# A change to a kernel

A Trainium2 kernel in Tile. Each change is traced through the code before it is run; then its result is given, and at the end why.

## The inputs

From the reference program:

~~~python
D_MODEL = 1024
BATCH = 1
SEQ = 1024
DEPTH = 2
CHUNK = 64
Q_BLOCK = 128
N_MIXERS = 2
N_HEADS = 16
HEAD_DIM = 64
D_ATT = N_HEADS * HEAD_DIM
SSM_GROUP = 16
D_SSM = D_MODEL
N_GROUPS = D_SSM // SSM_GROUP
STATE = 64
_FF_RAW = -(-8 * D_MODEL // 3)
D_FF = -(-_FF_RAW // 256) * 256
N_FOX = (DEPTH + 1) // 2
N_S5 = DEPTH // 2
EPS = 1e-6
DT_MIN = 1e-3
DT_MAX = 1e-1
kernel_name = 'hybrid_fox_s5_sandwich_trunk'
~~~

The reference program's inputs, by name, type and shape:

~~~text
x: float32 [1, 1024, 1024]
fox_w_in: float32 [1, 1024, 4112]
fox_b_f: float32 [1, 16]
fox_q_gain: float32 [1, 64]
fox_k_gain: float32 [1, 64]
fox_w_out: float32 [1, 1024, 1024]
s5_w_in: float32 [1, 1024, 1024]
s5_log_dt: float32 [1, 64]
s5_lam_re: float32 [1, 64, 64]
s5_lam_im: float32 [1, 64, 64]
s5_b_re: float32 [1, 64, 64, 16]
s5_b_im: float32 [1, 64, 64, 16]
s5_c_re: float32 [1, 64, 16, 64]
s5_c_im: float32 [1, 64, 16, 64]
s5_d: float32 [1, 1024]
s5_w_glu: float32 [1, 1024, 1024]
s5_w_out: float32 [1, 1024, 1024]
mix_pre_gain: float32 [2, 1024]
mix_post_gain: float32 [2, 1024]
ffn_pre_gain: float32 [2, 1024]
ffn_post_gain: float32 [2, 1024]
ffn_w_gate: float32 [2, 1024, 2816]
ffn_w_up: float32 [2, 1024, 2816]
ffn_w_down: float32 [2, 2816, 1024]
~~~

## The kernel

This version passes the check below. Parts that the changes do not touch are left out, as marked.

~~~python
import math
from contextlib import ExitStack, nullcontext
import concourse.bass as bass
import concourse.tile as tile
from concourse import mybir
from concourse.masks import make_identity
from concourse._compat import with_exitstack
F32 = mybir.dt.float32
F32R = mybir.dt.float32r
AF = mybir.ActivationFunctionType
ALU = mybir.AluOpType
P = 128
D = 1024
NT = 8
NH = 16
HD = 64
FF = 2816
NF = FF // P
EPS = 1e-6
NEG = -1e30
NPG = 35
LNEXP = 'natural_log_exp_and_others'
MAGIC = 1.5 * 2.0 ** 23
PROJ = (0, 1)
GP = 0
LAG = 6
AX = 1.0
PTB = (2,)
PVB = (3,)
def f32(ap):
    return ap.bitcast(F32)
class Rings:
    def __init__(self, tc, pool, n):
        self.pool, self.n, self.uid, self.r = pool, n, 0, {}
    def set(self, **rings):
        for k, v in rings.items():
            self.r[k] = [list(v), 0]
    def __call__(self, ring, shape=(P, D), dt=F32):
        r = self.r[ring]
        pg = r[0][r[1] % len(r[0])]
        r[1] += 1
        self.uid += 1
        return self.pool.tile(list(shape), dt, tag=f"p{pg}", name=f"{ring}_{self.uid}")
class Half:
    def __init__(self, parts, hf):
        self.t, self.c = parts, slice(hf * 512, hf * 512 + 512)
    def __getitem__(self, i):
        return self.t[i[1] // 4][:, i[1] % 4, self.c]
def weave(*streams):
    st = [[g, 0.0, max(t, 1e-6)] for g, t in streams]
    while st:
        s = min(st, key=lambda e: e[1] / e[2])
        try:
            s[1] += next(s[0])
        except StopIteration:
            st.remove(s)
def run(g):
    for _ in g:
        pass
def chain(*gs):
    for g in gs:
        yield from g
class Trunk:
    def __init__(self, ctx, tc, A, out):
        self.tc, self.nc, self.A, self.out = tc, tc.nc, A, out
        nc = self.nc
        mk = lambda name, bufs, **k: ctx.enter_context(tc.tile_pool(name=name, bufs=bufs, **k))
        self.cst = mk("cst", 1)
        self.hp = mk("hp", 4)
        self.pp = mk("pp", 1)
        self.sm = mk("sm", 4)
        self.ps = mk("ps", 1, space=bass.MemoryType.PSUM).tile([P, 8 * 512], F32, name="ps")
        self.nS, self.slots = 0, (0, 2)
        self.dr = mk("dr", 1, space=bass.MemoryType.DRAM)
        self.uid = 0
        self.R = Rings(tc, self.pp, NPG)
        self.R.set(raw=[0, 1, 2], wh=[3, 4], wl=[5, 6])
        self.B = {}
        c = self.cst
        self.ident = c.tile([P, P], F32, name="ident")
        make_identity(nc, self.ident)
        self.eps = c.tile([P, 1], F32, name="eps")
        nc.vector.memset(self.eps, EPS)
        self.one = c.tile([P, 1], F32, name="one")
        nc.vector.memset(self.one, 1.0)
        self.lsub, self.proj = nc.vector, PROJ
        self.W, self.loaded, self.cut, self.taken, self.done = [], [], [], 0, {None}
    def nm(self, s):
        self.uid += 1
        return f"{s}{self.uid}"
    def S(self, name, shape=(P, D)):
        self.nS += 1
        return self.bank(self.slots[self.nS % len(self.slots)], 2, shape)
    def bank(self, i, n, shape):
        m = 1
        for x in shape[1:]:
            m *= x
        ps = self.ps[:, i * 512:i * 512 + m]
        if len(shape) == 3:
            ps = ps.rearrange("p (a b) -> p a b", b=shape[2])
        elif len(shape) == 4:
            ps = ps.rearrange("p (a b c) -> p a b c", b=shape[2], c=shape[3])
        return ps
    def pb(self, ring, shape=(P, 512)):
        r = self.B.setdefault(ring, [0])
        bank = ring[r[0] % len(ring)]
        r[0] += 1
        return self.bank(4 + bank, 1, shape)
    def small(self, name, shape=(P, 1)):
        return self.sm.tile(list(shape), F32, tag=name, name=self.nm(name))
    def dram(self, name, shape):
        return self.dr.tile(list(shape), F32, tag=name, name=name)
    def bcast(self, v, n, parts=P):
        return bass.AP(tensor=v.tensor, offset=v.offset, ap=[[0, parts], [1, n]])
    def plan(self, *items):
        self.W += items
    def _load(self, i):
        if i < len(self.W) and i == len(self.loaded) and self.W[i][3] in self.done:
            src, shape = self.W[i][:2]
            raw = self.R("raw", shape)
            self.nc.sync.dma_start(raw, src)
            self.loaded.append(raw)
    def _cut(self, i):
        if i < len(self.W) and i == len(self.cut) and self.W[i][4] in self.done:
            self._load(i)
            src, shape, rings = self.W[i][:3]
            raw = self.loaded[i]
            if callable(rings):
                self.cut.append(rings(raw))
            else:
                h, l = self.R(rings[0], shape, F32R), self.R(rings[1], shape, F32R)
                self.split(h, l, raw)
                self.cut.append((h, l))
            self._load(i + 1)
            self._load(i + 2)
    def split(self, h, l, src):
        self.nc.scalar.copy(h, src)
        self.lsub.tensor_sub(l, src, f32(h))
    def take(self, ahead=1):
        i = self.taken
        self.taken += 1
        for j in range(i, i + 1 + ahead):
            self._cut(j)
        return self.cut[i]
    def cols(self, W, col):
        return (W[:, col:col + P].rearrange("(k p) n -> p k n", p=P), (P, 8, P), ("wh", "wl"), None, None)
    def rows(self, W, row, rings):
        return (W[row:row + P, :], (P, D), rings, None, None)
    def mm3(self, ps, lh, ll, rh, rl, start, stop):
        mm = self.nc.tensor.matmul
        mm(ps, lh, rh, start=start, stop=False)
        mm(ps, lh, rl, start=False, stop=False)
        mm(ps, ll, rh, start=False, stop=stop)
    def fm(self, ps, w, hT, half, step=4):
        wh, wl = w
        h, l = hT[half]
        for k in range(8):
            self.mm3(ps, wh[:, k, :], wl[:, k, :], h[:, k, :], l[:, k, :], k == 0, k == 7)
            if k % step == step - 1:
                yield 0.65 * step
    def new_hT(self):
        return [tuple(self.hp.tile([P, 8, 512], F32R, tag="H", name=self.nm("hT")) for _ in range(2))
                for _ in range(2)]
    def rstd(self, src, junk, cuts=1, out=None):
        nc = self.nc
        V = nc.vector
        ss, n = self.small("ss"), D // cuts
        for i in range(cuts):
            s = slice(i * n, i * n + n)
            part = self.small("sp") if i else ss
            nc.scalar.activation(junk[:, s], src[:, s], AF.Square, accum_out=part)
            if i:
                V.tensor_add(ss, ss, part)
        rt = self.small("rt")
        self.sqrt = nc.scalar.activation(rt, ss, AF.Sqrt, bias=self.eps, scale=1.0 / D)
        v, t, rr = self.small("vv"), self.small("tt"), self.small("rr") if out is None else out
        V.tensor_scalar(v, ss, -0.5 / D, -0.5 * EPS, op0=ALU.mult, op1=ALU.add)
        V.reciprocal(rr, rt)
        V.scalar_tensor_tensor(t, rr, v, rr, op0=ALU.mult, op1=ALU.mult)
        V.scalar_tensor_tensor(rr, t, 1.5, rr, op0=ALU.add, op1=ALU.mult)
        return rr
    def norm(self, src, gain, out, pool=False):
        nc = self.nc
        rr = self.rstd(src, out)
        if pool:
            nc.gpsimd.tensor_mul(out, src, gain)
            self.poolop = nc.gpsimd.tensor_scalar(out, out, rr, 1.0, op0=ALU.mult, op1=ALU.mult)
        else:
            nc.vector.scalar_tensor_tensor(out, src, rr, gain, op0=ALU.mult, op1=ALU.mult)
    def to_fm(self, xn, hl, banks):
        nc = self.nc
        for k0 in (0, 4):
            ps = self.pb(banks, (P, 4, P))
            for k in range(4):
                nc.tensor.transpose(ps[:, k, :], xn[:, (k0 + k) * P:(k0 + k + 1) * P], self.ident)
            h, l = hl(k0)
            nc.scalar.copy(h, ps)
            nc.vector.tensor_sub(l, ps, f32(h))
    def hT_dst(self, hT, tb):
        h, l = hT[tb // 4]
        c = (tb % 4) * P
        return lambda k0: (h[:, k0:k0 + 4, c:c + P], l[:, k0:k0 + 4, c:c + P])
    def gain(self, ring, v):
        g = self.R(ring)
        self.nc.sync.dma_start(g, self.bcast(v, D))
        return g
    def fox_setup(self):
        nc, A, c = self.nc, self.A, self.cst
        self.bones = c.tile([P, P], F32R, name="bones")
        nc.vector.memset(f32(self.bones), 0.0)
        for i in range(2):
            nc.vector.memset(f32(self.bones[i * 64:i * 64 + 64, i * 64:i * 64 + 64]), 1.0)
        self.cmask = c.tile([P, P], F32, name="cmask")
        nc.gpsimd.memset(self.cmask, 0.0)
        nc.gpsimd.affine_select(out=self.cmask, in_=self.cmask, compare_op=ALU.is_ge, fill=NEG, base=0,
                                pattern=[[-1, P]], channel_multiplier=1)
        self.gcol = []
        for nm_, s in (("fox_q_gain", HD ** -0.5), ("fox_k_gain", 1.0)):
            t = c.tile([P, 1], F32, name=nm_ + "c")
# ... lines 220 to 225 left out
        self.bf = c.tile([NH, 1], F32, name="bf")
# ... lines 227 to 230 left out
        nc.sync.dma_start(raw, A["fox_w_in"][0][:, 4 * D:4 * D + NH].rearrange("(k p) n -> p k n", p=P))
        nc.gpsimd.memset(f32(self.wf[:, :, NH:32]), 0.0)
        nc.gpsimd.tensor_copy(self.wf[:, :, 0:NH], raw)
        nc.gpsimd.tensor_sub(self.wf[:, :, 32:48], raw, f32(self.wf[:, :, 0:NH]))
        self.negc = self.dram("negc", [NH, D])
    def forget_logits(self, hT):
        nc, R = self.nc, self.R
        wfs = self.wf
        z, t1, ones = (R("fg", (NH, D)) for _ in range(3))
        nc.gpsimd.memset(ones, 1.0)
        for hf in range(2):
            ps = self.pb(self.proj)
# ... lines 243 to 253 left out
    def forget_sum(self):
        nc = self.nc
        z, t1, ones = self.fgt
        nc.scalar.activation(t1, z, AF.Abs)
        nc.scalar.activation(t1, t1, AF.Exp, scale=-1.0)
        nc.scalar.activation(t1, t1, AF.Ln, bias=self.one[0:NH])
        nc.vector.tensor_scalar_mul(z, z, -1.0)
        nc.vector.scalar_tensor_tensor(t1, z, 0.0, t1, op0=ALU.max, op1=ALU.add)
        nc.vector.tensor_tensor_scan(z, ones, t1, 0.0, op0=ALU.mult, op1=ALU.add)
        nc.sync.dma_start(self.negc, z)
    def qk_proj(self, w, hT, hf, st):
        nc = self.nc
        if "p" not in st:
            st["p"] = [self.R(f"p{i}", dt=F32R) for i in st["pages"]]
        ps = self.pb(self.proj)
        yield from self.fm(ps, w, hT, hf)
        X, Y = st[hf] = self.R("pt", (P, 2, 512)), self.R("pt", (P, 2, 512), F32R)
        nc.scalar.activation(X[:, 0], ps, AF.Square)
        nc.vector.tensor_copy(X[:, 1], ps)
        nc.scalar.copy(Y[:, 0], X[:, 0])
        nc.vector.tensor_sub(Y[:, 1], X[:, 0], f32(Y[:, 0]))
    def qk_norm(self, which, hf, st):
        nc = self.nc
        X, Y = st[hf]
# ... lines 278 to 288 left out
        for i in range(2):
# ... lines 290 to 293 left out
            if which:
                nc.gpsimd.tensor_copy(h2, f32(h))
                h2 = st["p"][2][r, s]
            nc.vector.tensor_sub(h2, qs[r], f32(h))
        yield 0.45
    def v_proj(self, w, hT, res, between):
# ... lines 300 to 303 left out
        def tr(hf):
            p2 = self.pb(self.proj, (P, 4, 2, HD))
            for i in range(4):
                tb = hf * 4 + i
                nc.tensor.transpose(p2[:, i].rearrange("p a b -> p (a b)"), vf[:, tb * P:tb * P + P], self.ident)
            nc.scalar.copy(vt[hf][:, :, :, 0:HD], p2)
            nc.vector.tensor_sub(vt[hf][:, :, :, HD:P], p2, f32(vt[hf][:, :, :, 0:HD]))
        for hf in range(2):
# ... lines 312 to 314 left out
            if hf:
                tr(0)
                yield 0.5
            else:
                yield from between
        tr(1)
        yield 0.5
    def qkv(self, hT, res, hp):
        v = []
        q = dict(pages=[9, 11] if hp == 0 else self.qkp[0])
        k = dict(pages=[7, 8, 10] if hp == 0 else self.qkp[1])
        self.qkp = [q["pages"][0], k["pages"][0]], ([12, 13, 14] if hp == 0 else self.qkp[2]), [q["pages"][1]] + k["pages"][1:]
        if hp == 0:
            self.lsub = self.nc.gpsimd
            with self.tc.issue_after(self.poolop.ins):
                wq, wk = self.take(), self.take(0)
# ... lines 331 to 343 left out
            yield from self.qk_norm(0, 1, q)
        else:
            wk = self.take()
            yield from self.qk_proj(wk, hT, 0, k)
# ... lines 348 to 354 left out
            yield from self.qk_norm(0, 0, q)
        last = self.qk_norm(0, 1, q) if hp else self.qk_norm(1, 1, k)
        yield from self.v_proj(wv, hT, v, last)
        res.update(q=q["p"], k=k["p"], v=v)
    def gate(self, hp, o, hT, og_d):
        nc = self.nc
        w = self.take()
        sg = self.R("pt")
        og = self.R("pt" if hp < 7 else "ogk", (P, 8, P))
        for hf in range(2):
            ps = self.pb(self.proj)
# ... lines 366 to 371 left out
        if hp < 7:
            nc.sync.dma_start(og_d[hp * P:hp * P + P, :], og.rearrange("p a b -> p (a b)"))
        else:
            self.lastk = og
        self.done.add(f"og{hp}" if hp < 7 else "og")
    def attend(self, c, o):
        nc = self.nc
        units = [(h, qb) for h in range(NH) for qb in range(8)]
        An, pt, Pt, pv = {}, {}, {}, {}
        def load_bias(h):
            An[h] = self.R("An")
            nc.sync.dma_start(An[h], self.bcast(self.negc[h:h + 1, :], D))
        def scores(h, qb):
# ... lines 385 to 401 left out
            nc.vector.reciprocal(ri, rs)
            nc.gpsimd.tensor_scalar(p[:, :nk], p[:, :nk], ri, 1.0, op0=ALU.mult, op1=ALU.mult)
        def transposes(h, qb):
            j, qq = qb // 2, qb % 2
# ... lines 406 to 418 left out
        def values(h, j):
# ... lines 420 to 429 left out
            for n, (kb, i) in enumerate(seq):
                lo = P if kb == last else 0
                nc.tensor.matmul(out[:, lo:], vt[kb // 4][:, kb % 4, h2, :], t[kb // 4][i][:, kb % 4, lo:],
                                 start=(n == 0), stop=(n == len(seq) - 1))
# ... lines 434 to 456 left out
    def fox(self, hT, og_d, begin, outr):
# ... lines 458 to 464 left out
        def until(hp):
            while held and held[0][1] <= hp:
                yield held[0][0]
                held.clear()
                for x in att:
                    held.append(x)
                    break
        for hp in range(8):
            if hp == 7:
                a, f, b = self.qkp
                pages = f + [15, 16, 29, 33] + a + b + [17, 18, 19, 20]
                self.R.set(woh=pages[0::2], wol=pages[1::2], **outr)
            fill = [self.pre_out(4)] if hp == 7 else [self.qkv(hT, c[hp + 1], hp + 1)]
            if hp:
                fill.insert(GP, self.gate(hp - 1, o, hT, og_d))
            weave((until(hp), 28.5 * AX), (chain(*fill), 34.0 * (hp < 7) + 10.4 * (hp > 0)))
        run(self.gate(7, o, hT, og_d))
    def pre_out(self, n):
        self.wo_pre = []
        for _ in range(n):
            self.wo_pre.append(self.take())
            yield 2.0
    def out_proj(self, xload, gpost, gpre, x_d):
# ... lines 488 to 494 left out
        def after(tb, ps):
            x, y = R("x"), R("y")
            nc.sync.dma_start(x, xload(tb))
            self.norm(ps, g1, y)
            nc.vector.tensor_add(x, x, y)
            nc.sync.dma_start(x_d[:, tb, :], x)
            y = R("y")
            self.norm(x, g2, y)
            return y
        pend = []
        for tb in range(8):
            sh, sl = act if tb == 0 else self.take()
            ps = self.S("pso")
            for k in range(8):
# ... lines 509 to 517 left out
    def ffn_plan(self, i, sizes, extra=()):
        A = self.A
# ... lines 520 to 536 left out
    def ffn(self, parts, hT, finish, beside=iter(()), extra=0):
# ... lines 538 to 555 left out
        def down(fs, g, pi):
            w = [self.take() for f in fs]
            n = len(fs)
            for tb in range(8):
# ... lines 560 to 562 left out
                for nh in range(2):
# ... lines 564 to 567 left out
                    if pi == 0:
                        nc.scalar.copy(m[tb][:, c], ps)
                    else:
                        nc.vector.tensor_add(m[tb][:, c], m[tb][:, c], ps)
                if pi == len(parts) - 1:
# ... lines 573 to 586 left out
    def exp(self, x, out, tmp):
        V = self.nc.vector
# ... lines 589 to 602 left out
        V.scalar_tensor_tensor(q, q, 1.0, e, op0=ALU.add, op1=ALU.mult)
        V.scalar_tensor_tensor(out, x, -87.3, q, op0=ALU.is_ge, op1=ALU.mult)
    def s5_small(self):
        nc, A, c, R = self.nc, self.A, self.cst, self.R
        V = nc.vector
# ... lines 608 to 610 left out
        def tmp2():
            cnt[0] += 1
            return rw[:, cnt[0] - 1, 0:2]
# ... lines 614 to 626 left out
        def tmp():
            used[0] += 1
            return w[:, used[0] - 1]
        L = [tmp() for _ in range(4)]
# ... lines 631 to 638 left out
        m8 = self.m8 = c.tile([P, 32], F32, name="m8")
# ... lines 640 to 642 left out
        hpi = c.tile([P, 1], F32, name="hpi")
        V.memset(hpi, math.pi / 2)
        ang, n, r, sn, cs = (w[:, 8 + 3 * i:11 + 3 * i] for i in range(5))
        used[0] = 23
        for i, k in enumerate((1.0, 8.0, 128.0)):
# ... lines 648 to 655 left out
        ts(r, r, 3.1415925, -3.1415925, op0=ALU.min, op1=ALU.max)
        nc.scalar.activation(sn, r, AF.Sin)
        nc.scalar.activation(cs, r, AF.Abs)
        nc.scalar.activation(cs, cs, AF.Sin, bias=hpi, scale=-1.0)
# ... lines 660 to 669 left out
            V.memset(X[:, 0, 0], 1.0)
            V.memset(X[:, 1, 0], 0.0)
        tt(Pre[:, 1], mag, cs[:, 0], op=ALU.mult)
        tt(Pim[:, 1], mag, sn[:, 0], op=ALU.mult)
        for X, i in ((R1, 1), (R2, 2)):
            V.tensor_copy(X[:, 0, 1], cs[:, i])
            V.tensor_copy(X[:, 1, 1], sn[:, i])
        kk = R("s5t2", (P, 2, 16, 32))
        def powers(X, top):
            n = 1
            while n < top:
                c_ = min(n, top - n)
                self.cmul(X[:, 0, n + 1:n + 1 + c_], X[:, 1, n + 1:n + 1 + c_], X[:, 0, 1:1 + c_], X[:, 1, 1:1 + c_],
                          X[:, 0, n:n + 1].to_broadcast([P, c_, 32]), X[:, 1, n:n + 1].to_broadcast([P, c_, 32]),
                          kk[:, 0, :c_], kk[:, 1, :c_])
                n += c_
        powers(pw, 8)
        powers(R1, 15)
        powers(R2, 7)
        z = self.z = c.tile([P, 2, 32], F32, name="z5")
        u1, u2, u3, nre = tmp(), tmp(), tmp(), tmp()
        ar, ai = Pre[:, 1], Pim[:, 1]
        tt(u1, lre, lre, op=ALU.mult)
        tt(u2, lim, lim, op=ALU.mult)
        tt(u1, u1, u2, op=ALU.add)
        V.reciprocal(u1, u1)
        V.tensor_scalar_add(nre, ar, -1.0)
        for o, (a1, b1, a2, b2), op in ((0, (nre, lre, ai, lim), ALU.add), (1, (ai, lre, nre, lim), ALU.subtract)):
            tt(u2, a1, b1, op=ALU.mult)
            tt(u3, a2, b2, op=ALU.mult)
            tt(u2, u2, u3, op=op)
            tt(z[:, o], u2, u1, op=ALU.mult)
        self.pw, self.R1, self.R2 = pw, R1, R2
    def cmul(self, ore, oim, xr, xi, yr, yi, k1, k2):
        tt = self.nc.vector.tensor_tensor
        tt(k1, xr, yr, op=ALU.mult)
        tt(k2, xi, yi, op=ALU.mult)
        tt(ore, k1, k2, op=ALU.subtract)
        tt(k1, xr, yi, op=ALU.mult)
        tt(k2, xi, yr, op=ALU.mult)
        tt(oim, k1, k2, op=ALU.add)
    def s5_params(self):
        nc, A, R = self.nc, self.A, self.R
        for _ in range(2):
            yield
        self.s5_small()
        yield
        braw, kk = R("s5w0", (P, 2, 32, 16)), R("s5w1", (P, 2, 32, 16))
        for i, k in enumerate(("s5_b_re", "s5_b_im")):
            nc.sync.dma_start(braw[:, i], A[k][0].rearrange("(a b) p c -> (b p) a c", b=2))
        nc.vector.tensor_scalar_mul(braw[:, 1], braw[:, 1], -1.0)
        self.bb = R("bb", (P, 2, 32, 16))
        zr, zi = (self.z[:, i, :, None].to_broadcast([P, 32, 16]) for i in range(2))
        self.cmul(self.bb[:, 0], self.bb[:, 1], braw[:, 0], braw[:, 1], zr, zi, kk[:, 0], kk[:, 1])
        yield
        craw = [R(f"s5w{i}", (P, 8, 2, HD)) for i in range(2)]
        for i, k in enumerate(("s5_c_re", "s5_c_im")):
            for d in range(2):
                nc.sync.dma_start(craw[i][:, :, d], A[k][0].rearrange("(t g) c p -> (g c) t p", g=8))
        self.cc = R("cc", (P, 2, 32, 16))
        for i in range(2):
            ps = self.S("psC", (P, 8, P))
            for t in range(8):
                nc.tensor.transpose(ps[:, t], craw[i][:, t].rearrange("p d s -> p (d s)"), self.ident)
            for d in range(2):
                r = slice(d * 64, d * 64 + 64)
                nc.scalar.copy(self.cc[r, i].rearrange("p (t a) c -> p t a c", t=8),
                               ps[r].rearrange("p t (a b c) -> p t a b c", b=2, c=16)[:, :, :, d])
        yield
        self.T_d, self.rot_d, self.cp_d = (self.dram(n, [8, P, D]) for n in ("T_d", "rot_d", "cp_d"))
        self.KT_d = self.dram("KT_d", [8, 16, D])
        sh, G = (P, 4, 8, 16), nc.gpsimd
        half = [slice(i * 64, i * 64 + 64) for i in range(2)]
        def finish(ch, bp):
            ps = self.S("psT", (P, 4, 2, P))
            for q in range(4):
                for i in range(2):
                    nc.tensor.transpose(ps[:, q, i], bp[:, i, q].rearrange("p j c -> p (j c)"), self.ident)
            T = R("s5w1", (P, D))
            nc.scalar.copy(T, ps.rearrange("p a b c -> p (a b c)"))
            nc.sync.dma_start(self.T_d[ch], T)
        bp = None
        for ch in range(8):
            if ch:
                finish(ch - 1, bp)
            pr = slice(4 * ch, 4 * ch + 4)
            rot, k = R("s5w0", sh[:1] + (2,) + sh[1:]), R("s5w1", sh[:1] + (2,) + sh[1:])
            def e1(i):
                return self.R1[:, i, :, pr].rearrange("p n a -> p a n")[:, :, None, :].to_broadcast(sh)
            def e2(i):
                return self.R2[:, i, :, pr].rearrange("p n a -> p a n")[:, :, :, None].to_broadcast(sh)
            self.prod(G, rot[:, 0], e1(0), e2(0), e1(1), e2(1), ALU.subtract, k[:, 0])
            self.prod(G, rot[:, 1], e1(0), e2(1), e1(1), e2(0), ALU.add, k[:, 1])
            nc.sync.dma_start(self.rot_d[ch], rot.rearrange("p i a b c -> p (i a b c)"))
            cp, kg = R("s5w0", (P, 4, 2, 8, 16)), R("s5w1", (P, 2, 4, 8, 16))
            for i, op in enumerate((ALU.add, ALU.subtract)):
                G.tensor_tensor(kg[:, 0], self.coef(self.cc, i, pr), self.pwr(0, 0, pr), op=ALU.mult)
                G.tensor_tensor(kg[:, 1], self.coef(self.cc, 1 - i, pr), self.pwr(1, 0, pr), op=ALU.mult)
                for gi in range(2):
                    nc.scalar.copy(self.bs[half[i], :, gi], self.bb[half[gi], i, pr])
                    G.tensor_tensor(cp[half[i], :, gi], kg[half[gi], 0], kg[half[gi], 1], op=op)
            cp = cp.rearrange("p q g t c -> p q g (t c)")
            nc.sync.dma_start(self.cp_d[ch], cp.rearrange("p q g n -> p (q g n)"))
            dd = self.dd
            v = A["s5_d"][0]
            nc.sync.dma_start(dd.rearrange("p a b -> p (a b)"),
                              bass.AP(tensor=v.tensor, offset=v.offset + ch * P, ap=[[0, 16], [1, P]]))
            G.tensor_mul(dd, dd, self.ident[0:16, None, 0:16].to_broadcast([16, 8, 16]))
            yield
            pk = self.S("psK", (P, 4, P))
            for q in range(4):
                for gi in range(2):
                    nc.tensor.matmul(pk[gi * 64:gi * 64 + 16, q], self.bs[:, q, gi], cp[:, q, gi], start=True, stop=True)
            KT = R("s5w1", (16, 4, 2, P))
            for gi in range(2):
                nc.scalar.copy(KT[:, :, gi], pk[gi * 64:gi * 64 + 16])
            KT = KT.rearrange("p q g n -> p (q g) n")
            G.tensor_add(KT[:, :, 0:16], KT[:, :, 0:16], dd)
            nc.sync.dma_start(self.KT_d[ch], KT.rearrange("p g n -> p (g n)"))
            bp, k = R("s5w0", (P, 2, 4, 8, 16)), R("s5w1", (P, 2, 4, 8, 16))
            self.prod(G, bp[:, 0], self.coef(self.bb, 0, pr), self.pwr(0, 1, pr), self.coef(self.bb, 1, pr),
                      self.pwr(1, 1, pr), ALU.subtract, k[:, 0])
            self.prod(G, bp[:, 1], self.coef(self.bb, 0, pr), self.pwr(1, 1, pr), self.coef(self.bb, 1, pr),
                      self.pwr(0, 1, pr), ALU.add, k[:, 1])
            yield
        finish(7, bp)
    def pwr(self, i, o, pr):
        return self.pw[:, i, o:o + 8, pr].rearrange("p n a -> p a n")[:, :, :, None].to_broadcast((P, 4, 8, 16))
    def coef(self, X, i, pr):
        return X[:, i, pr, None, :].to_broadcast((P, 4, 8, 16))
    def prod(self, eng, out, x1, y1, x2, y2, op, k):
        eng.tensor_tensor(out, x1, y1, op=ALU.mult)
        eng.tensor_tensor(k, x2, y2, op=ALU.mult)
        eng.tensor_tensor(out, out, k, op=op)
    def s5_tables(self, ch):
        R, dma = self.R, self.nc.sync.dma_start
        T, rot = R("T", (P, 4, 2, P)), R("rot", (P, 2, 4, P))
        dma(T.rearrange("p a b c -> p (a b c)"), self.T_d[ch])
        dma(rot.rearrange("p a b c -> p (a b c)"), self.rot_d[ch])
        self.tab[ch] = [T, rot]
        yield
        cp = R("cp", (P, 4, 2, P))
        dma(cp.rearrange("p a b c -> p (a b c)"), self.cp_d[ch])
        self.tab[ch].append(cp)
        if ch < 3:
            self.M.append(R("M", (P, 8, P)))
            self.nc.gpsimd.memset(self.M[ch], 0.0)
        M, KT = self.M[ch % 3], self.KT_d[ch].rearrange("p (g n) -> p g n", n=P)
        for j in range(8):
            s = 7 - j
            dma(M[j * 16:j * 16 + 16, :, s * 16:], KT[:, :, 0:P - s * 16])
    def s5_states(self, ch):
        nc, R = self.nc, self.R
        V = nc.vector
        T, rot = self.tab[ch][:2]
        cs, sn = rot[:, 0], rot[:, 1]
        ps = self.S("psu", (P, 8, P))
        with self.in_turn():
            for g in range(8):
                self.pe = nc.tensor.transpose(ps[:, g], self.U[ch][:, g].rearrange("p j c -> p (j c)"), self.ident)
        u = R("u", (P, 8, P))
        nc.scalar.copy(u, ps)
        yield 0.9
        E = [self.pb((0, 1), (P, 4, P)) for _ in range(2)]
        with self.in_turn():
            for q in range(4):
                for gi in range(2):
                    r = slice(gi * 64, gi * 64 + 64)
                    for i in range(2):
                        self.pe = nc.tensor.matmul(E[i][r, q], T[:, q, i, r], u[:, 2 * q + gi], start=True, stop=True)
        yield 3.4
        Z, k = R("Z", (P, 2, 4, P)), R("k", (P, 2, 4, P))
        V.tensor_mul(Z[:, 0], cs, E[0])
        V.tensor_mul(k[:, 0], sn, E[1])
        V.tensor_mul(Z[:, 1], cs, E[1])
        V.tensor_mul(k[:, 1], sn, E[0])
        V.tensor_add(Z[:, 0], Z[:, 0], k[:, 0])
        V.tensor_sub(Z[:, 1], Z[:, 1], k[:, 1])
        yield 0.1
        for i in range(2):
            for q in range(4):
                V.tensor_tensor_scan(k[:, i, q], self.m8[:, 4 * ch + q:4 * ch + q + 1].to_broadcast([P, P]), Z[:, i, q],
                                     0.0, op0=ALU.mult, op1=ALU.add)
        yield 0.1
        S = R("S5", (P, 4, 2, P))
        V.memset(S[:, :, :, 0:1], 0.0)
        a, b_ = slice(0, P - 1), slice(1, P)
        for i, op in enumerate((ALU.subtract, ALU.add)):
            W = R("W", (P, 2, 4, P))
            V.tensor_mul(W[:, 0, :, a], cs[:, :, a], k[:, i, :, a])
            (nc.gpsimd if i >= 1 else V).tensor_mul(W[:, 1, :, a], sn[:, :, a], k[:, 1 - i, :, a])
            for gi in range(2):
                r, r2 = slice(i * 64, i * 64 + 64), slice(gi * 64, gi * 64 + 64)
                nc.gpsimd.tensor_tensor(S[r, :, gi, b_], W[r2, 0, :, a], W[r2, 1, :, a], op=op)
        self.st[ch] = u, S
        yield 0.1
    def in_turn(self):
        return self.tc.issue_after(self.pe.ins) if self.pe else nullcontext()
    def s5_out(self, ch, yT):
        nc, R = self.nc, self.R
        cp, M = self.tab[ch][2], self.M[ch % 3]
        u, S = self.st[ch]
        Y = R("Y", (P, 8, P))
        py = [self.pb((2, 3), (P, 4, P)) for _ in range(2)]
        for gi in range(2):
            with self.in_turn():
                for q in range(4):
                    nc.tensor.matmul(py[gi][:, q], u[:, 2 * q + gi], M[:, 2 * q + gi], start=True, stop=False)
                    self.pe = nc.tensor.matmul(py[gi][:, q], S[:, q, gi], cp[:, q, gi], start=False, stop=True)
            nc.scalar.activation(Y.rearrange("p t (q g c) -> p g q t c", g=2, c=16)[:, gi],
                                 py[gi].rearrange("p q (t c) -> p q t c", c=16), AF.Gelu_apprx_tanh)
            yield 2.6
        yield 0.1
        ps = self.S("psY", (P, 8, P))
        with self.in_turn():
            for t in range(8):
                self.pe = nc.tensor.transpose(ps[:, t], Y[:, t], self.ident)
        for hf in range(2):
            h, l = yT[hf]
            src = ps[:, hf * 4:hf * 4 + 4].rearrange("p a b -> p (a b)")
            nc.scalar.copy(h[:, ch], src)
            nc.vector.tensor_sub(l[:, ch], src, f32(h[:, ch]))
        yield 0.9
    def s5_w_in_cut(self, k):
        def cut(raw):
            if k == 0:
                self.wi5 = self.new_hT()
            for hf in range(2):
                h, l = self.wi5[hf]
                s = raw[:, hf * 512:hf * 512 + 512]
                self.nc.scalar.copy(h[:, k], s)
                self.nc.gpsimd.tensor_sub(l[:, k], s, f32(h[:, k]))
        return cut
    def s5_in(self, tb, x, rr):
        nc = self.nc
        h, l = self.R("ih", (P, 8, P), F32R), self.R("il", (P, 8, P), F32R)
        for k0 in (0, 4):
            ps = self.pb((0, 1, 2, 3), (P, 4, P))
            for k in range(4):
                nc.tensor.transpose(ps[:, k], x[:, (k0 + k) * P:(k0 + k + 1) * P], self.ident)
            for k in range(4):
                g = self.g5[:, k0 + k:k0 + k + 1]
                nc.scalar.activation(h[:, k0 + k], ps[:, k], AF.Copy, scale=g)
            for k in range(4):
                g = self.g5[:, k0 + k:k0 + k + 1]
                nc.vector.scalar_tensor_tensor(l[:, k0 + k], ps[:, k], g, f32(h[:, k0 + k]), op0=ALU.mult,
                                               op1=ALU.subtract)
        for hf in range(2):
            wh, wl = self.wi5[hf]
            pu = self.bank(2 * hf + tb % 2, 1, (P, 512))
            for k in range(8):
                self.mm3(pu, h[:, k], l[:, k], wh[:, k], wl[:, k], k == 0, k == 7)
            for c in range(4):
                u, p = self.U[4 * hf + c][:, :, 7 - tb], pu[:, c * P:c * P + P].rearrange("p (g c) -> p g c", c=16)
                if c % 2:
                    nc.scalar.activation(u, p, AF.Copy, scale=rr)
                else:
                    nc.vector.tensor_scalar_mul(u, p, rr)
            yield
    def s5_mix(self, fill):
        parts = [], []
        yT = [tuple(Half(p, hf) for p in parts) for hf in range(2)]
        st = {ch: self.s5_states(ch) for ch in range(2)}
        self.slots = (0,)
        def step(d, ch, n=1):
            for _ in range(n):
                if ch in d:
                    next(d[ch], None)
        tab = {ch: self.s5_tables(ch) for ch in range(1, 8)}
        def fills(n):
            for _ in range(n):
                next(fill, None)
        step(st, 0, 3)
        fills(1)
        step(tab, 1)
        fills(1)
        step(tab, 1)
        step(st, 0, 8)
        step(st, 1, 2)
        for ch in range(8):
            if ch in (0, 2):
                for p in parts:
                    p.append(self.hp.tile([P, 4, D], F32R, tag="H", name=self.nm("yT")))
            out = self.s5_out(ch, yT)
            step(st, ch + 1)
            if ch == 7:
                with self.in_turn():
                    next(gl)
            if ch == 0:
                fills(1)
                step(tab, 2)
                fills(1)
                step(tab, 2)
            next(out)
            if ch == 2:
                run(fill)
                self.slots = (0, 2)
            if ch + 2 < 8:
                st[ch + 2] = self.s5_states(ch + 2)
                step(st, ch + 2)
            next(out)
            step(tab, ch + 3)
            step(st, ch + 1)
            if ch == 1:
                fills(2)
            if ch == 4:
                self.R.set(raw=[23, 24])
                self.done.add("glu")
                self._load(self.taken)
                self._load(self.taken + 1)
            if ch == 6:
                gl = self.glu_start(yT)
                next(gl)
            step(st, ch + 2)
            step(st, ch + 1)
            next(out, None)
            next(out, None)
            step(tab, ch + 3)
        return yT
    def glu_start(self, yT):
        self.R.set(wh=[19, 20], wl=[21, 22])
        self.glu0 = {}
        def start(f, ps):
            w = self.take(1 - f)
            self.glu0[f] = [(p, self.fm(p, w, yT, hf, 2)) for hf, p in enumerate(ps)]
            for _ in range(2):
                for p, g in self.glu0[f]:
                    next(g)
        ps = self.S("pglu", (P, 2, 512))
        self.slots = (2 - self.slots[self.nS % 2],)
        start(0, [ps[:, 0], ps[:, 1]])
        yield
        for p, g in self.glu0[0]:
            next(g)
        start(1, [self.pb((0, 1)) for _ in range(2)])
        yield
    def glu(self, yT, gs_d):
        nc, R = self.nc, self.R
        self.slots = (0, 2)
        R.set(wh=[4, 3], wl=[6, 5])
        self.wo_pre = []
        for f in range(8):
            w = self.take() if f not in self.glu0 else None
            gt = R("gt" if f < 7 else "gtk")
            if f >= 1:
                self.wo_pre.append(self.take())
            for hf in range(2):
                s = slice(hf * 512, hf * 512 + 512)
                ps, g = self.glu0[f][hf] if f in self.glu0 else (self.pb((0, 1, 2, 3)), None)
                run(g or self.fm(ps, w, yT, hf))
                sg = R("sg5", (P, 512))
                nc.scalar.activation(sg, ps, AF.Sigmoid)
                h, l = yT[hf]
                nc.vector.tensor_add(gt[:, s], f32(h[:, f]), f32(l[:, f]))
                nc.vector.tensor_mul(gt[:, s], gt[:, s], sg)
            if f < 7:
                nc.sync.dma_start(gs_d[f * P:f * P + P, :], gt)
                if f == 6:
                    self.done.add("gs6")
            else:
                self.lastk = gt.rearrange("p (a b) -> p a b", b=P)
        self.done.add("gs")
@with_exitstack
def trunk(ctx: ExitStack, tc: tile.TileContext, A, out):
    T = Trunk(ctx, tc, A, out)
    nc, R = T.nc, T.R
    rg = lambda a, b: list(range(a, b))
    Wi = A["fox_w_in"][0]
    og_d = T.dram("og_d", [D, D])
    gs_d = T.dram("gs_d", [D, D])
    x1_d, x2_d, x3_d = (T.dram(f"x{i}_d", [P, 8, D]) for i in (1, 2, 3))
    def wo(W, k):
        return T.rows(W, k * P, ("woh", "wol"))
    def act_plan(src, name):
        def cut(tb):
            def f(raw):
                h, l = R("wh", (P, 8, P), F32R), R("wl", (P, 8, P), F32R)
                T.split(h[:, 0:7], l[:, 0:7], raw)
                T.split(h[:, 7], l[:, 7], T.lastk[:, tb])
                return h, l
            return f
        return [(src[0:7 * P, tb * P:tb * P + P].rearrange("(k p) n -> p k n", p=P), (P, 7, P), cut(tb), name + "6",
                  name) for tb in range(8)]
    for hp in range(8):
        if hp == 0:
            T.plan(*(T.cols(Wi, j * D) for j in range(3)))
        it = [[T.cols(Wi, j * D + (hp + 1) * P) for j in (1, 0, 2)]] if hp < 7 else []
        if hp:
            it.insert(GP, [T.cols(Wi, 3 * D + (hp - 1) * P)])
        for x in it:
            T.plan(*x)
    act = act_plan(og_d, "og")
    wos = [wo(A["fox_w_out"][0], k) for k in range(8)]
    T.plan(*wos[:4], T.cols(Wi, 3 * D + 7 * P), act[0], *wos[4:], *act[1:])
    parts0 = T.ffn_plan(0, [2] * 11,
                        [T.rows(A["s5_w_in"][0], k * P, T.s5_w_in_cut(k)) for k in range(8)])
    for f in range(8):
        T.plan(T.cols(A["s5_w_glu"][0], f * P)[:3] + (("glu",) * 2 if f == 0 else (None,) * 2))
        if f >= 1:
            T.plan(wo(A["s5_w_out"][0], f - 1))
    act = act_plan(gs_d, "gs")
    T.plan(act[0], wo(A["s5_w_out"][0], 7), *act[1:])
    parts1 = T.ffn_plan(1, [2] * 9 + [4])
    OUTR = dict(woh=rg(7, 15), wol=rg(15, 23), x=[23, 24], y=[25, 26, 27], gn=[28, 29, 30])
    FFNR = dict(gh=rg(7, 10), gl=rg(10, 13), wdh=rg(13, 16), wdl=rg(16, 19), m=rg(19, 27), s=[27, 28])
    OUT0 = dict(x=[23, 24], y=[25, 26, 27],
                gn=[21, 22], ogk=[32])
    R.set(**FFNR)
    R.set(pw=[29], R1=[30], R2=[31], s5t0=[34], s5t1=[32], s5t2=[33], s5w0=[28], s5w1=[32], fx=[32, 4], fj=[28, 6],
          ih=[7, 13, 14, 17, 27, 19, 21, 23], il=[10, 16, 15, 18, 3, 20, 22, 24], U=[8, 9, 11, 12, 0, 1, 2, 5], bb=[34],
          cc=[33], cp=[34, 13, 17], T=[33, 7, 14], M=[30, 16, 18], rot=[29, 10, 15], u=[25, 8, 9], Z=[4], k=[6],
          S5=[26, 11, 3], Y=[27], W=[28, 32], gt=[31, 32], sg5=[33], gtk=[34])
    R.set(**{f"p{i}": [i] for i in range(7, 15)}, vt=rg(15, 19), pth=rg(19, 22), ptl=rg(22, 25), pt=rg(25, 29) + [23, 24], An=[29, 30], Pt=[31, 32],
          o=[33, 34], x=[15, 16, 17, 18, 22, 13], y=[30, 12, 14], gn=[33], wf=[34], wr=[32], fg=[19, 20, 21])
    x0 = A["x"][0]
    hT = T.new_hT()
    g0 = []
    def first_norm(tbs, banks):
        for tb in tbs:
            T.norm(xs[tb], g0[0], ys[tb], tb % 2 == 1)
            T.to_fm(ys[tb], T.hT_dst(hT, tb), banks)
            yield 1.0
    xs, ys = {}, {}
    for tb in range(8):
        xs[tb], ys[tb] = R("x"), R("y")
        nc.sync.dma_start(xs[tb], x0[tb * P:tb * P + P, :])
        if tb == 0:
            g0.append(T.gain("gn", A["mix_pre_gain"][0]))
        if tb == 3:
            T._load(0)
            T._load(1)
    T.fox_setup()
    run(first_norm(range(0, 4), (0, 1, 2, 3)))
    T.fox(hT, og_d, first_norm(range(4, 8), (2, 3)), OUT0)
    xr = x0.rearrange("(p b) d -> p b d", b=8)
    hT = T.out_proj(lambda tb: xr[:, tb, :], A["mix_post_gain"][0], A["ffn_pre_gain"][0], x1_d)
    R.set(**FFNR)
    orr = out[0].rearrange("(p b) d -> p b d", b=8)
    gp = []
    ys = []
    def fin0(tb, m):
        if not gp:
            gp.append(T.gain("s", A["ffn_post_gain"][0]))
            R.set(wh=[3], wl=[5])
        x = R("fx")
        nc.sync.dma_start(x, x1_d[:, tb, :])
        rr = T.rstd(m, R("fj"))
        nc.vector.scalar_tensor_tensor(m, m, rr, gp[0], op0=ALU.mult, op1=ALU.mult)
        nc.vector.tensor_add(m, x, m)
        nc.sync.dma_start(x2_d[:, tb, :], m)
        ys.append((m, T.rstd(m, R("fj"), out=T.rr5[:, tb:tb + 1])))
    R.set(s=[27])
    T.ffn(parts0, hT, fin0, T.s5_params(), 8)
    T.U = [R("U", (P, 8, 8, 16)) for _ in range(8)]
    T.tab, T.st, T.M, T.pe = {}, {}, [], None
    ins = [T.s5_in(tb, *ys[tb]) for tb in range(8)]
    run(T.s5_tables(0))
    for tb in range(8):
        next(ins[tb])
        if tb >= LAG:
            next(ins[tb - LAG])
    yT = T.s5_mix(next(i) for i in ins[8 - LAG:])
    R.set(raw=[0, 1, 2], **OUTR)
    T.glu(yT, gs_d)
    hT = T.out_proj(lambda tb: x2_d[:, tb, :], A["mix_post_gain"][1], A["ffn_pre_gain"][1], x3_d)
    R.set(**FFNR)
    R.set(gh=[7, 8, 9, 29], gl=[10, 11, 12, 30], wdh=[13, 14, 15, 31], wdl=[16, 17, 18, 32])
    gp1 = []
    def fin1(tb, m):
        if not gp1:
            R.set(x=[3, 4], y=[5, 6], j=[0, 1])
            gp1.append(T.gain("s", A["ffn_post_gain"][1]))
        x, y = R("x"), R("y")
        nc.sync.dma_start(x, x3_d[:, tb, :])
        cuts = 2 if tb == 7 else 1
        n = D // cuts
        for i in range(0, D, n):
            (nc.gpsimd if tb < 6 else nc.vector).tensor_mul(y[:, i:i + n], m[:, i:i + n], gp1[0][:, i:i + n])
        rr = T.rstd(m, R("j"), cuts)
        for i in range(0, D, n):
            s = slice(i, i + n)
            nc.vector.scalar_tensor_tensor(x[:, s], y[:, s], rr, x[:, s], op0=ALU.mult, op1=ALU.add)
            nc.sync.dma_start(orr[:, tb, s], x[:, s])
    T.ffn(parts1, hT, fin1)
_INS = ['x', 'fox_w_in', 'fox_b_f', 'fox_q_gain', 'fox_k_gain', 'fox_w_out', 's5_w_in', 's5_log_dt', 's5_lam_re',
        's5_lam_im', 's5_b_re', 's5_b_im', 's5_c_re', 's5_c_im', 's5_d', 's5_w_glu', 's5_w_out', 'mix_pre_gain',
        'mix_post_gain', 'ffn_pre_gain', 'ffn_post_gain', 'ffn_w_gate', 'ffn_w_up', 'ffn_w_down']
_OUTS = [((1, 1024, 1024), 'float32')]
def kernel(**inputs):
    import numpy as _np
    import concourse.bacc as _bacc
    import concourse.tile as _tile
    from concourse import mybir as _mybir
    from concourse.bass_utils import run_bass_kernel_spmd as _run
    nc = _bacc.Bacc("TRN2", target_bir_lowering=False, num_devices=1)
    arrays, args = {}, {}
    for name in _INS:
        a = _np.ascontiguousarray(inputs[name])
        arrays[f"in_{name}_dram"] = a
        args[name] = nc.dram_tensor(f"in_{name}_dram", a.shape, _mybir.dt.from_np(a.dtype), kind="ExternalInput").ap()
    outs = []
    for i, (shape, dtype) in enumerate(_OUTS):
        dt = _mybir.dt.from_np(_np.dtype(dtype))
        outs.append(nc.dram_tensor(f"out_{i}_dram", shape, dt, kind="ExternalOutput").ap())
# ... lines 1174 to 1178 left out
~~~

## The check

Each version is built for the chip and then run in the instruction-level simulator with its race detector on. The run must end, and the outputs must be finite and agree with the reference within bounds. A version can fail by a data race, a semaphore race, a deadlock, NaN or inf, wrong values, a read of memory that it has not written, or a refusal by the build. The simulator fills memory that was never written with NaN and refuses most reads of bytes that still belong to an earlier tile. Tile gives a tile its slot at its first write; tiles of one tag take their slots in the order in which the code first writes them, while other ready work may be reordered; a deadlock over slots is found when the kernel is built. The race detector takes semaphore waits and drains, with what follows from them, as order. Queue order serves between TensorE's matmuls and transposes, except in the row-tile case below; on another engine it does not order a compute instruction's write after an earlier compute instruction's read, whatever the distance. It also counts as data races, when nothing orders them, two engines on one PSUM bank and 32-partition quadrant, reads included; two matmuls from different row tiles of one tiling mode into one bank and quadrant; and two Pool instructions in which different Q7 cores both read or both write the same 16 partitions, the cores being counted from each operand's start partition. A wait on an engine's compute instruction covers its earlier compute instructions. Most reads of SBUF or PSUM bytes last written under another tensor's name are refused, padding included.

## Change 1, to the kernel above

~~~diff
--- before.py
+++ after.py
@@ -23,7 +23,7 @@
 MAGIC = 1.5 * 2.0 ** 23
 PROJ = (0, 1)
 GP = 0
-LAG = 6
+LAG = 8
 AX = 1.0
 PTB = (2,)
 PVB = (3,)
@@ -857,7 +857,7 @@
         for i, op in enumerate((ALU.subtract, ALU.add)):
             W = R("W", (P, 2, 4, P))
             V.tensor_mul(W[:, 0, :, a], cs[:, :, a], k[:, i, :, a])
-            (nc.gpsimd if i >= 1 else V).tensor_mul(W[:, 1, :, a], sn[:, :, a], k[:, 1 - i, :, a])
+            V.tensor_mul(W[:, 1, :, a], sn[:, :, a], k[:, 1 - i, :, a])
             for gi in range(2):
                 r, r2 = slice(i * 64, i * 64 + 64), slice(gi * 64, gi * 64 + 64)
                 nc.gpsimd.tensor_tensor(S[r, :, gi, b_], W[r2, 0, :, a], W[r2, 1, :, a], op=op)
@@ -972,12 +972,12 @@
             step(st, ch + 1)
             if ch == 1:
                 fills(2)
-            if ch == 4:
+            if ch == 2:
                 self.R.set(raw=[23, 24])
                 self.done.add("glu")
                 self._load(self.taken)
                 self._load(self.taken + 1)
-            if ch == 6:
+            if ch == 2:
                 gl = self.glu_start(yT)
                 next(gl)
             step(st, ch + 2)
~~~

### Trace

1. Hunks in order.
   - `LAG = 8` moves the second half of each `s5_in` generator: `ih`/`il` pages, banks 2 and 3, `U[4..7]`.
   - In `s5_states` the `W[:, 1]` product for `i == 1` goes from `nc.gpsimd` to `V`: `W`, `sn`, `k`.
   - The raw reset and `done.add("glu")` move from ch 4 to ch 2: pages 23, 24.
   - `glu_start` and its first `next(gl)` move from ch 6 to ch 2: pages 19 to 22, one `S` slot, `yT`.

2. LAG. In `trunk`, `if tb >= LAG` is never true, so all eight first halves run, and `ins[8 - LAG:]` is `ins[0:]`. In `s5_mix` the fills are ins 0, ins 1 around `step(tab, 1)`; ins 2, ins 3 at ch 0 around `step(tab, 2)`; ins 4, 5 at ch 1; ins 6, 7 by `run(fill)` at ch 2. Is any `U[4..7]` read too early? `st[4]` is created and stepped at ch 2 after `run(fill)`, so U[4] is complete by then.

3. Are pages reused before their half is consumed? T/rot of table 1 take 7 and 10 (ins 0, just filled). cp/M of table 1 take 13 and 16 (ins 1). Table 2 takes 14, 15 after ins 2, then 17, 18 after ins 3. `S5` of ch 2 takes page 3 at ch 1, on its fifth step, after `fills(2)` has used il of ins 4. These agree.

4. Page 27 does not agree in program order: `Y=[27]` is first written by `s5_out(0)` at ch 0, while ih of ins 4 is also 27 and its last readers come at ch 1. Is this a slot cycle? The waiting instruction is the ScalarE Gelu. The matmuls that release page 27 write bank 2 (`2 * hf + tb % 2`), free once ins 2 is evacuated, and read only h, l and `wi5`. They stand in no `in_turn` block and need neither Y nor anything made from Y. They are ready work that can go ahead of the Gelu. So the order is awkward, but the printed lines show no cycle.

5. PSUM for the later fills: `self.slots = (0,)` holds `S` to banks 0 and 1 until `run(fill)` is over, and E and py use banks 4 to 7. Banks 2 and 3 stay with the fills.

6. The W product on `V`: SBUF operands starting at partition 0, fp32, legal on VectorE. The GpSimd combine then reads W across engines, an edge that Tile tracks through the tile. Nothing is left open here.

7. Raw at ch 2: pages 23 and 24 belonged to ins 7, read in `run(fill)` earlier in the same trip. `wh=[19, 20], wl=[21, 22]` belonged to ins 5 and 6, also read by then. `pglu` takes one of slots 0 and 2, and `self.slots` keeps the other for later `S` calls. Space is in order.

8. What does `glu_start` read? `start(0, ...)` makes `self.fm(p, w, yT, hf, 2)` and does `for _ in range(2)` with `next(g)`. With step 2, `fm` yields after k = 1 and k = 3, so two nexts issue k = 0, 1, 2, 3 for both halves. `h[:, k, :]` goes through `Half.__getitem__` to `self.t[0][:, k, c]`. Columns 0 to 3 of the first part are therefore read at ch 2.

9. Who writes them? `nc.scalar.copy(h[:, ch], src)` and the `tensor_sub` into `l[:, ch]`, in the third segment of `s5_out(ch)`. In trip 2, `out` has had two nexts (the two `gi` halves) when `next(gl)` is reached; the two `next(out, None)` calls come further down. So only columns 0 and 1 are written. Column 2 is written later in this trip, column 3 in trip 3. At the old place, ch 6, columns 0 to 5 were there.

10. Can the scheduler put those writes first? Dependencies follow program order: the later copy into column 2 is a write after the matmul's read, so the matmul goes first on every schedule. The first part is tag "H" with four slots, all held before by the four `wi5` tiles; its first write gives it a slot, and bytes of columns 2 and 3 still hold `wi5` data. The simulator refuses such a read.

11. The rest of `glu_start`: the second next at ch 7 reads k = 4, 5, written at ch 4 and 5, and `start(1)` reads 0 to 3, written by then. No second fault there.

12. Weighing: the page 27 ordering is possible trouble at build, without a shown cycle. The read of `yT` columns 2 and 3 before their writers is certain. Forecast: the simulator stops at the gate matmul with k = 2 on bytes of an earlier tile.

Verdict before the run: it reads memory that it has not written, or goes out of bounds (chance of passing: 3 in 100).

### Result

The version read memory that it had not written, or went out of bounds.

~~~text
RuntimeError: Attempt to read data for sbuf tensor yT717_13030 (id: 1833) accessed memory that's potentially conflicting with
  - hT642_12037 (line 162, id: 1688)
~~~

## Trying a fix

Steps 8 to 10 found it. The refused read is of yT717_13030 (id 1833); hT642_12037 (line 162, id 1688) is the earlier `wi5` tile. The start needs columns 0 to 3 written, which first holds at ch 4; only the `glu_start` condition must move.

~~~diff
--- before.py
+++ after.py
@@ -978,5 +978,5 @@
                 self._load(self.taken)
                 self._load(self.taken + 1)
-            if ch == 2:
+            if ch == 4:
                 gl = self.glu_start(yT)
                 next(gl)
~~~

Trip 3 ends with column 3 written, so k = 0 to 3 at ch 4 read finished columns; the second `next(gl)` at ch 7 reads columns 4 and 5, also written. Pages 19 to 24 have no other user after `run(fill)`, and `S` keeps one slot from ch 4. The page 27 order already passed the build. A hidden race around the deferred fills remains the main risk, and a small one. Chance of passing: 88 in 100.

The patched version passed the check.

The run confirms that the read fault is gone with `glu_start` at `ch == 4`, and that `LAG = 8`, the `V` product and the raw reset at `ch == 2` pass together; none was tried alone, and the patched version was not run on a chip. The patch cures the fault: columns 0 to 3 are written before they are read. It gives up the two earliest trips; for this read a later trip, up to the old `ch == 6`, would also do. One sentence of the try is too broad: pages 19 to 24 have no other user within `s5_mix`, but `OUTR` gives 19 to 22 to `wol` and 23 and 24 to `x` after it.

## Why change 1 failed

The rule comes from the check: most reads of bytes that still belong to an earlier tile are refused. A matmul may read a `yT` column only after the `s5_out` that writes it in program order. Before the change, `glu_start` at `ch == 6` came after six finished trips, so its four k steps read written columns. On a chip (not run) the matmuls would take stale weights and give a wrong gate, since by the code the writers come later.

The trace in hindsight. The forecast was right in the kind of failure and in the tiles, and steps 8 to 10 decided it; the message does not name the column or the matmul.

One detail is false. Step 9 puts the copies "in the third segment of `s5_out(ch)`". The segments end at the `yield 2.6` that runs twice, at `yield 0.1` and at `yield 0.9`, so the copies stand in the fourth. The conclusion holds, because both `next(out, None)` calls come after `next(gl)`.

The patched version keeps `LAG = 8`, the `V` product and the raw reset at `ch == 2`. It therefore settles for the checker the doubts of steps 2 to 6, the page 27 order of step 4 among them, and the raw pages of step 7. The `wh`/`wl` pages and the `pglu` slot of step 7 moved with `glu_start` to `ch == 4`, and no passing run had them at `ch == 2`. Step 4 leaned on the scheduler's freedom to reorder.

To carry over. When a consumer generator is moved to an earlier trip of a software-pipelined loop, count how many k steps it issues at once and compare that with the columns whose producer has already been stepped at that point of the trip.
